# A change to a kernel

A Trainium2 kernel in raw Bass. Each change is traced through the code before it is run; then its result is given, and at the end why.

## The inputs

From the reference program:

~~~python
D_MODEL = 1024
BATCH = 1
SEQ = 128
DEPTH = 2
DEC_BATCH = 1
DEC_SEQ = 512
PAST_LEN = 128
GRID_W = 64
HEAD_DIM = 64
NA_HEADS = 8
NA_WIDTH = NA_HEADS * HEAD_DIM
FNET_GROUPS = 4
FNET_GROUP_DIM = 128
FNET_WIDTH = FNET_GROUPS * FNET_GROUP_DIM
WIN_ROWS = 8
WIN_COLS = 16
D_FF = 2816
N_SUB = 3
N_MOD = 3 * N_SUB
IN_WIDTH = 3 * NA_WIDTH + FNET_WIDTH + 2 * D_MODEL
Q_BLOCK = 128
ATTN_SCALE = HEAD_DIM ** -0.5
ALPHA = (2 * DEPTH) ** 0.25
BETA = (8 * DEPTH) ** -0.25
LN_EPS = 1e-5
NEG_INF = -1e30
kernel_name = 'hybrid_fnet_natten_macaron_deepnorm_step'
_drawn_inputs = setup_inputs
def setup_inputs(seed: int = 0) -> dict:
    key = jax.random.key(seed)
    ks = jax.random.split(key, 20)
    nrm = lambda k_, shape, s: jax.random.normal(k_, shape, jnp.float32) * s
    return {
        'x_prompt': nrm(ks[0], (BATCH, SEQ, D_MODEL), 1.0),
        'x_sample': nrm(ks[1], (DEC_BATCH, DEC_SEQ, D_MODEL), 1.0),
        'cache_k': nrm(ks[2], (DEC_BATCH, DEPTH, NA_HEADS, PAST_LEN, HEAD_DIM), 1.0),
        'cache_v': nrm(ks[3], (DEC_BATCH, DEPTH, NA_HEADS, PAST_LEN, HEAD_DIM), 1.0),
        'c': nrm(ks[4], (DEC_BATCH, D_MODEL), 1.0),
        'c_ctx': nrm(ks[5], (D_MODEL,), 1.0),
        'w_ada': nrm(ks[6], (DEPTH, D_MODEL, N_MOD * D_MODEL), 0.5 * D_MODEL ** -0.5),
        'b_ada': nrm(ks[7], (DEPTH, N_MOD * D_MODEL), 0.01),
        'ln_g': 1.0 + nrm(ks[8], (DEPTH, N_SUB, D_MODEL), 0.01),
        'ln_b': nrm(ks[9], (DEPTH, N_SUB, D_MODEL), 0.01),
        'w_ff1_up': nrm(ks[10], (DEPTH, D_MODEL, 2 * D_FF), D_MODEL ** -0.5),
        'w_ff1_down': nrm(ks[11], (DEPTH, D_FF, D_MODEL), BETA * D_FF ** -0.5),
        'w_in': nrm(ks[12], (DEPTH, D_MODEL, IN_WIDTH), D_MODEL ** -0.5),
        'rpb': nrm(ks[13], (DEPTH, NA_HEADS, 2 * WIN_ROWS - 1, 2 * WIN_COLS - 1), 0.02),
        'w_fourier': nrm(ks[14], (DEPTH, FNET_WIDTH, D_MODEL), BETA * FNET_WIDTH ** -0.5),
        'w_na_out': nrm(ks[15], (DEPTH, NA_WIDTH, D_MODEL), BETA * NA_WIDTH ** -0.5),
        'w_out': nrm(ks[16], (DEPTH, D_MODEL, D_MODEL), BETA * D_MODEL ** -0.5),
        'w_ff2_up': nrm(ks[17], (DEPTH, D_MODEL, 2 * D_FF), D_MODEL ** -0.5),
        'w_ff2_down': nrm(ks[18], (DEPTH, D_FF, D_MODEL), BETA * D_FF ** -0.5),
    }
def setup_inputs(seed=0):
    import zlib
    import numpy as np
    out = dict(_drawn_inputs(seed))
    spreads = {}
    factors = {'cache_k': 8.0, 'cache_v': 8.0, 'b_ada': 4.264, 'rpb': 8.0, 'w_na_out': 3.68}
    for name, (base, spread) in spreads.items():
        noise = np.random.default_rng([zlib.crc32(name.encode()), seed]).standard_normal(out[name].shape)
        drawn = base * np.exp(spread * noise) if base else spread * noise
        out[name] = __import__('jax').numpy.asarray(drawn.astype(out[name].dtype))
    for name, factor in factors.items():
        out[name] = (out[name] * factor).astype(out[name].dtype)
    return out
~~~

## The kernel

This version passes the check below. Parts that the changes do not touch are left out, as marked.

~~~python
import numpy as np
from contextlib import ExitStack
import concourse.bass as bass
import concourse.mybir as mybir
F32 = mybir.dt.float32
F32R = mybir.dt.float32r
BF16 = mybir.dt.bfloat16
ALU = mybir.AluOpType
ACT = mybir.ActivationFunctionType
AX_X = mybir.AxisListType.X
P = 128
D = 1024
KD = D // P
DEPTH = 2
LAT, CTX = 512, 128
T = LAT + CTX
HT = T // 2
# ... lines 18 to 38 left out
LAST_CUT = 384
LAST_SEGS = (((0, LAST_CUT, 0),), ((LAST_CUT, LAT, 0), (LAT, T, 1)))
ADA_SUB = 3 * KD
TILES = 92
USES = 199
PIECES = 11
OPERANDS = (("part", 0), ("sum", 0), ("sum", 1), ("part", 1), ("sum", 2), ("sum", 3), ("part", 3))
SEVEN = 16
# ... lines 47 to 56 left out
    def __init__(self, sem, per_layer, first=0):
        self.sem, self.per_layer, self.first = sem, per_layer, first
        self.base, self.n = first, 0
    def at(self, back=0):
        return self.base + (self.n - back)
    def next(self, k=1):
        self.n += k
        return self.at()
# ... lines 65 to 78 left out
def build(nc, a):
    ctx = ExitStack()
    with ctx:
        def sb(name, shape, dt=F32):
            return ctx.enter_context(nc.sbuf_tensor(name, shape, dt))
        def sem(name):
            return ctx.enter_context(nc.semaphore(name))
        X = sb("X", [P, KD, T])
        u0 = -(-nc.sbuf_base // 32) * 32
        Uh = sb("Uh", [P, KD, T], F32R)
        Ul = sb("Ul", [P, KD, T], F32R)
        sums_at = [nc.alloc_sbuf_tensor_at(f"sums{i}", [P, KD, T], F32, offset=u0 + i * 4 * KD * T) for i in range(2)]
        w_raw = sb("w_raw", [P, 2, 16, P])
        w_hi = sb("w_hi", [P, 2, 16, P], F32R)
        w_lo = sb("w_lo", [P, 2, 16, P], F32R)
        ada_w = sb("ada_w", [P, 2, D])
        junk = sb("junk", [P, D], BF16)
        csilu = sb("csilu", [P, 2, D])
# ... lines 97 to 103 stand in the diff
        lnb0 = sb("lnb0", [P, DEPTH * 3 * KD])
        bada = sb("bada", [P, (1 + DEPTH * 3) * ADA_SUB])
        mods = [sb(f"mods{s}", [P, 2, ADA_SUB]) for s in range(3)]
        acc4 = sb("acc4", [P, 2, 2])
        lnm = sb("lnm", [P, 2, 2, KD])
        epsc = sb("epsc", [P, 1])
        zone_bytes = 92288
        z0 = -(-nc.sbuf_base // 32) * 32
        sb("zone", [P, zone_bytes // 4 + 8])
        def at(name, off, shape, dt=F32):
            size = 4 * int(np.prod(shape[1:]))
            assert off + size <= zone_bytes, (name, off + size)
            return nc.alloc_sbuf_tensor_at(name, shape, dt, offset=z0 + off)
        Hh = at("Hh", 51200, [P, 8, T], F32R)
        Hl = at("Hl", 71680, [P, 8, T], F32R)
        sg = at("sg", 0, [P, 2, HT])
        hf = at("hf", 2560, [P, 2, HT])
        std = at("std", 33280, [P, 2, HT])
        u32 = at("u32", 35840, [P, 8, HT])
        u32_first = at("u32_first", 0, [P, 4, HT])
        def u32_of(h, k):
            return u32[:, 2 * (k % 4) + k // 4 if h else k % 4, :]
        def u32_opening(h, k):
            return u32_of(1, k) if h else u32_first[:, k % 4, :]
# ... lines 128 to 133 stand in the diff
        last_sq = (at("last_sq0", 35840, [P, 4, LAST_CUT]), at("last_sq1", 51200, [P, KD, T - LAST_CUT]))
        def last_cols(h):
            return slice(LAST_CUT * h, T if h else LAST_CUT)
        def last_width(h):
            return T - LAST_CUT if h else LAST_CUT
        def spare(name, hi, lo):
            return at(name + "_hi", hi, [P, 16, P], F32R), at(name + "_lo", lo, [P, 16, P], F32R)
        spare_f = spare("spare_f", 5120, 13312)
        snaps = at("snaps", 5120, [P, 4, HT])
        Th = at("Th", 10240, [P, 4, 4, HT], F32R)
        Tl = at("Tl", 30720, [P, 4, 4, HT], F32R)
        def token_split(x, k):
            return x[:, (0, 1, 3, 2)[k], :, :]
# ... lines 147 to 165 left out
        u_rows = nc.alloc_sbuf_tensor_at("u_rows", [P, 2 * KD, T], F32R, offset=u0)
        def kept_block(w, j):
            hi, lo = w
            if lo is None:
                c = HT + (j % 2) * P
                return hi[:, j, :], u_rows[:, KD * (j // 8) + (j // 2) % 4, c:c + P]
            return hi[:, j, :], lo[:, j, :]
# ... lines 173 to 179 left out
        first_w = [at(f"first_w{i}", off, [P, D])[:, :] for i, off in enumerate(
# ... lines 181 to 211 left out
        def bank(u, b, lo, hi, p0=0, p1=P):
            return psum[p0:p1, 2 * (u % 4) + b, lo:hi]
# ... lines 214 to 223 left out
        def turned(i, lo, hi):
            return psum[:, 2 + i % 2, lo:hi]
# ... lines 226 to 264 left out
        s_fu = sem("first_u_rounded")
        s_scaled = sem("x_scaled")
        s_init = sem("constants_ready")
        s_full = sem("psum_full")
        s_free = sem("psum_free")
        s_func = sem("function_done")
        s_h = sem("hidden_ready")
        s_dve = sem("vector_step")
        s_mods = sem("mods_ready")
        s_u32 = sem("modulated")
        s_u = sem("u_ready")
        s_mean = sem("mean_ready")
        s_xc = sem("centred")
        s_sq = sem("squared")
# ... lines 279 to 284 stand in the diff
        s_std = sem("deviation_ready")
        s_xn = sem("normed")
        s_y = sem("post_norm_done")
        s_att = sem("attention_inputs")
        s_max = sem("max_ready")
        s_sc = sem("scores_ready")
        s_exp = sem("exp_done")
        s_o = sem("head_output_ready")
        s_scl = sem("probs_scaled")
        s_fhi = sem("fourier_piece_rounded")
        s_of = sem("head_output_stored")
        s_fill = sem("fourier_piece_ready")
        s_fev = sem("fourier_piece_stored")
        s_pt = sem("probs_transposed")
# ... lines 299 to 323 left out
        def make(which, **other):
            per = dict(PER_LAYER)
            sems = dict(
                tile=s_wstart, use=s_free, full=s_full, func=s_func, h=s_h, mods=s_mods, u32=s_u32,
                sum=s_sum, added=s_added, sqsum=s_sqsum, var=s_var, std=s_std, u=s_u, mean=s_mean, xc=s_xc, sq=s_sq, xn=s_xn, y=s_y, att=s_att, max=s_max, scl=s_scl,
                sc=s_sc, exp=s_exp, of=s_of, fill=s_fill, fev=s_fev, fhi=s_fhi, pt=s_pt, ptc=s_ptc, o=s_o, mix=s_mix, mrg=s_mrg,
                kv=s_kv, ada=s_adone, dve=s_dve, wraw=s_wload[0], whi=s_whi, wsum=s_wsum,
                ophi=s_ophi, opsplit=s_opsplit, prod=s_prod, snap=s_snap, late=s_late, add=s_add, hsum=s_hsum, hhi=s_hhi,
                tsum=s_tsum, thi=s_thi, tlow=s_tlow)
            first = dict(use=4, tile=1, ada=1, u=2 * KD, u32=2 * KD, mrg=4, add=1) | other
            return {k: Count(sems[k], per[k], first.get(k, 0)) for k in which}
        @block.sync
        def _(sp):
            def chunks_of(k):
                for j in range(2):
# ... lines 339 to 341 left out
                    else:
                        sp.dma_start(first_w[2 * k + j], a["ada"][j * KD + k]).then_inc(s_ada0[k], 16)
            def x_block(k):
                sp.dma_start(X[:, k, :], a["xT"][k]).then_inc(s_x[k], 16)
# ... lines 346 to 376 left out
            with sp.Fori(10, DEPTH * TILES // 2) as j:
# ... lines 378 to 380 left out
            for h in range(2):
                for k in range(KD):
                    cols = slice(LAST_CUT * h, T if h else LAST_CUT)
                    sp.wait_ge(s_y, DEPTH * PER_LAYER["y"] - 2 * KD + (h * KD + k + 1))
                    sp.dma_start(a["yT"][k][:, cols], X[:, k, cols]).then_inc(s_out, 16)
            sp.wait_ge(s_out, 16 * 2 * KD)
        @block.tensor
        def _(pe):
            C = make("tile use full h u mean sum sqsum var att sc max scl pt ptc o of fill fev mix mrg opsplit prod snap tlow".split(), u=0)
# ... lines 390 to 431 left out
                for k in range(nk):
                    if ready is not None:
                        ready(k)
                    wh, wl = tiles.block()
                    wh, wl = wh[:, 0, :], wl[:, 0, :]
                    for i, (out, mv) in enumerate(zip(outs, moving)):
                        rh, rl = mv(k)
                        m1 = pe.matmul(out, wh, rh, start=(k == 0), stop=False)
                        tiles.started(m1)
                        pe.matmul(out, wh, rl, start=False, stop=False)
                        mm = pe.matmul(out, wl, rh, start=False, stop=(k == nk - 1))
                return mm
            def half(th, tl, h):
# ... lines 445 to 456 stand in the diff
            half_no = [0]
            def down_halves(nk, mh, ml, ready, spares):
                kept = []
                for h in range(2):
                    for pair in range(KD // 2):
                        u = next_use()
                        if (h, pair) == (1, 0):
                            un = next_use()
                        for b in range(2):
                            n = 2 * pair + b
                            for k in range(nk):
                                if n == 0:
                                    ready(h, k)
                                t, j = divmod(n * nk + k, 16)
                                if t == len(kept):
                                    kept.append(take(spares[t - 2] if t >= 2 else None))
                                wh, wl = kept_block(kept[t], j)
                                rh, rl = half(mh, ml, h)(k)
                                out = bank(u, b, 0, HT)
                                m1 = pe.matmul(out, wh, rh, start=(k == 0), stop=False)
                                if j == 0 and (t > 0) == (h == 1):
# ... lines 478 to 486 stand in the diff
                pe.wait_ge(s_sum, C["sum"].next())
                mm = pe.matmul(bank(u, 0, 0, last_width(h)), ones[:, :], last_total[:, last_cols(h)], start=True,
                               stop=(h == 0))
                if h == 1:
                    pe.wait_ge(s_lastx, 2)
                    mm = pe.matmul(bank(u, 0, 0, last_width(h)), ones[:, :], X[:, KD - 1, last_cols(h)], start=False,
                                   stop=True)
                mm.then_inc(s_mean, 1)
                C["mean"].next()
            def last_variance(u, h):
                out = bank(u, 1, 0, last_width(h))
                if h == 0:
                    pe.wait_ge(s_sqsum, C["sqsum"].next())
                    mm = pe.matmul(out, ones[:, :], last_sqtotal[:, last_cols(h)], start=True, stop=True)
                else:
                    for i in range(3):
                        pe.wait_ge(s_lastadd, i + 1)
                        pe.matmul(out, ones[:, :], last_sq[1][:, 2 * i, :], start=(i == 0), stop=False)
                    C["sqsum"].next()
                    for i in range(2):
                        pe.wait_ge(s_sq, DEPTH * PER_LAYER["sq"] - 1 + i)
                        mm = pe.matmul(out, ones[:, :], last_sq[1][:, KD - 2 + i, :], start=False, stop=(i == 1))
                mm.then_inc(s_var, 1)
                C["var"].next()
            def last_down(nk, mh, ml, ready, spares):
                kept = []
                for h in range(2):
                    for pair in range(KD // 2):
                        u = next_use()
                        if (h, pair) == (1, 0):
                            un = next_use()
                        for b in range(2):
                            n = 2 * pair + b
                            for k in range(nk):
                                if n == 0:
                                    ready(h, k)
                                t, j = divmod(n * nk + k, 16)
                                if t == len(kept):
                                    kept.append(take(spares[t - 2] if t >= 2 else None))
                                wh, wl = kept_block(kept[t], j)
                                rh, rl = mh[:, k, last_cols(h)], ml[:, k, last_cols(h)]
                                out = bank(u, b, 0, last_width(h))
# ... lines 529 to 665 left out
            def seven_products(i):
# ... lines 667 to 671 left out
                for _ in range(2):
# ... lines 673 to 677 left out
                    for j, (out, mv, start, copied) in enumerate(order):
                        if copied:
                            pe.wait_ge(s_snap, C["snap"].at(-copied))
                        if j < 6:
                            pe.wait_ge(s_opsplit, C["opsplit"].next())
# ... lines 683 to 685 left out
                        hi, lo = operand(w_hi, j, slot[0]), operand(w_lo, j, slot[0])
                        for k in range(4):
                            rh, rl = mv(k)
                            m1 = pe.matmul(out, hi[:, k, :], rh, start=(start and k == 0), stop=False,
# ... lines 690 to 692 left out
                            pe.matmul(out, hi[:, k, :], rl, start=False, stop=False, skip_group_check=not start)
# ... lines 694 to 698 left out
            def ffn(pending, last=False):
# ... lines 700 to 703 left out
                for group, size in enumerate(GROUPS):
# ... lines 705 to 722 left out
                    else:
# ... lines 724 to 726 left out
                        over(pe, size // 2, [(tile, 2), (use, 4), (C["prod"], 14), (C["opsplit"], 12), (C["snap"], 8)],
# ... lines 728 to 995 left out
        def _(act):
            C = make("use full func mods u32 u xc sq added var std xn y att max exp pt ptc o of fill fhi mrg ada kv wraw whi wsum prod snap late add hsum tsum".split())
            use = C["use"]
            w_slot, raw_slot = [0], [0]
            def round_tile(back=0, spare=None):
                r = raw_slot[0]
                raw_slot[0] ^= 1
                if r == 0:
                    C["wraw"].next(16)
                act.wait_ge(s_wload[r], C["wraw"].at())
                C["whi"].next()
                act.wait_ge(s_wstart, C["whi"].at(back))
                if spare is None:
                    hi = w_hi[:, w_slot[0], :, :]
                    w_slot[0] ^= 1
                else:
                    hi = spare[0][:, :, :]
                act.activation(hi, w_raw[:, r, :, :], ACT.Copy).then_inc(s_whi, 1)
            op_raw = [0]
            def round_operand(j):
                if j == 0:
# ... lines 1017 to 1019 left out
                    if r == 0:
                        C["wraw"].next(16)
                    act.wait_ge(s_wload[r], C["wraw"].at())
                    C["whi"].next()
                if OPERANDS[j][0] == "sum":
                    act.wait_ge(s_wsum, C["wsum"].next())
                act.activation(two_rows(operand(w_hi, j, w_slot[0])), operand_source(op_raw[0], j), ACT.Copy)\
                    .then_inc(s_ophi if j < 6 else s_whi, 1)
            def first_operands():
                act.wait_ge(s_wstart, C["whi"].at(-1))
                for j in range(4):
                    round_operand(j)
            def other_operands():
                act.wait_ge(s_wstart, C["whi"].at(-1))
# ... lines 1034 to 1106 left out
            def load_ada(chunk, s):
                act.dma_start(ada_w[:, s, :], a["ada"][chunk]).then_inc(s_aload[s], 16)
            def ada_pair():
                for s in (1, 0):
                    c = C["ada"].at()
# ... lines 1112 to 1115 left out
                    C["ada"].next()
            def last_squares(h):
                for k in range(KD):
                    act.wait_ge(s_xc, C["xc"].next())
                    if h == 0 and k >= 4:
                        act.wait_ge(s_added, C["added"].next())
                    slot = k % 4 if h == 0 else k
                    act.activation(last_sq[h][:, slot, :], X[:, k, last_cols(h)], ACT.Square).then_inc(s_sq, 1)
                    C["sq"].next()
                C["added"].next(2 if h == 0 else KD - 2)
            def last_deviation(u, h):
                act.wait_ge(s_var, C["var"].next())
                act.activation(last_std[:, last_cols(h)], bank(u, 1, 0, last_width(h)), ACT.Sqrt, bias=epsc[:, 0:1])                    .then_inc(s_std, 1)
# ... lines 1129 to 1131 left out
            def last_finish(l, s, h):
                for k in range(KD):
# ... lines 1134 to 1136 left out
                    x = X[:, k, last_cols(h)]
# ... lines 1138 to 1157 left out
            def squares(h):
                for k in range(KD):
                    act.wait_ge(s_xc, C["xc"].next())
                    if k >= 4:
                        act.wait_ge(s_added, C["added"].next())
                    act.activation(sq[:, k % 4, :], X[:, k, h * HT:(h + 1) * HT], ACT.Square).then_inc(s_sq, 1)
                    C["sq"].next()
                C["added"].next(2)
# ... lines 1166 to 1171 left out
            def finish(l, s, h, between=None):
                for k in range(KD):
                    act.wait_ge(s_xn, C["xn"].next())
                    C["u32"].next()
                    if (l, s) != (DEPTH - 1, 2):
                        act.wait_ge(s_u, C["u"].at() + (KD if h else k - 3))
                        for lo, hi, v in SEGS[h]:
                            i = act.activation(u32_of(h, k)[:, lo - h * HT:hi - h * HT], X[:, k, lo:hi], ACT.Identity,
# ... lines 1180 to 1183 left out
                    act.activation(X[:, k, h * HT:(h + 1) * HT], X[:, k, h * HT:(h + 1) * HT], ACT.Identity,
# ... lines 1185 to 1234 left out
            def opening():
                def first_input(h, k):
# ... lines 1237 to 1242 left out
                    for lo, hi, v in SEGS[h]:
                        q = act.activation(u32_opening(h, k)[:, lo - h * HT:hi - h * HT], X[:, k, lo:hi],
# ... lines 1245 to 1249 left out
                def scale_block(k):
                    act.activation(X[:, k, :], X[:, k, :], ACT.Copy, scale=ALPHA).then_inc(s_scaled, 1)
# ... lines 1252 to 1353 left out
            def round_piece(f):
                act.wait_ge(s_fill, C["fill"].next())
                if f < 5:
                    hi, src = Fh[:, f, :], piece_out(f, 256)
                elif f in (5, 6):
                    hi, src = PWh[:, f - 5, :], piece_out(f, LAT)
                elif f == 9:
                    hi, src = CXh[:, :, :], piece_out(f, LAT).rearrange("p (g n) -> p g n", g=2)
                else:
                    return
                act.activation(hi, src, ACT.Copy).then_inc(s_fhi, 1)
# ... lines 1365 to 1390 left out
            def mixing(l):
# ... lines 1392 to 1439 left out
                over(act, 2, [(use, 16), (C["full"], 16), (C["func"], 8), (C["mrg"], 8), (C["ada"], 8),
                              (C["wraw"], 48), (C["whi"], 6)], gates, act_met)
# ... lines 1442 to 1449 left out
            act.wait_ge(s_aload[0], (DEPTH * 3 * ADA_SUB // 2 + 1) * 16)
        @block.vector
        def _(dve):
            C = make("use full func h mods u32 u mean sum sq sqsum added std xc xn att kv max sc exp scl of fhi fill fev pt o mix mrg ada dve whi ophi opsplit wsum prod snap late add hsum hhi tsum thi tlow".split())
# ... lines 1454 to 1456 left out
            def low_tile(spare=None):
                r = raw_slot[0]
                raw_slot[0] ^= 1
                if spare is None:
                    hi, lo = w_hi[:, w_slot[0], :, :], w_lo[:, w_slot[0], :, :]
                    w_slot[0] ^= 1
                elif spare[1] is not None:
                    hi, lo = [w[:, :, :] for w in spare]
                dve.wait_ge(s_whi, C["whi"].next())
                if spare is not None and spare[1] is None:
                    lo = u_rows[:, :, HT:HT + 256].rearrange("p (a b) n -> p a b n", a=2)[:, :, 0:4, :]
                    dve.tensor_tensor(lo, in_rows(w_raw[:, r, :, :]), in_rows(spare[0][:, :, :]).bitcast(F32),
                                      ALU.subtract).then_inc(s_wsplit, 1)
                else:
                    dve.tensor_tensor(lo, w_raw[:, r, :, :], hi.bitcast(F32), ALU.subtract).then_inc(s_wsplit, 1)
            op_raw = [0]
            def low_operand(j):
# ... lines 1474 to 1476 left out
                if j < 6:
                    dve.wait_ge(s_ophi, C["ophi"].next())
                    C["opsplit"].next()
                else:
                    dve.wait_ge(s_whi, C["whi"].next())
                dve.tensor_tensor(two_rows(operand(w_lo, j, w_slot[0])), operand_source(op_raw[0], j),
                                  two_rows(operand(w_hi, j, w_slot[0])).bitcast(F32), ALU.subtract)\
                    .then_inc(s_opsplit if j < 6 else s_wsplit, 1)
            def weight_sums():
                r = op_raw[0]
                dve.wait_ge(s_opsplit, C["opsplit"].at())
                mark(dve.tensor_tensor(part_sum(0), part(r, 2), part(r, 3), ALU.add), "wsum")
                dve.wait_ge(s_wsum, C["wsum"].at())
                mark(dve.tensor_tensor(part_sum(1), part_sum(0), part(r, 0), ALU.subtract), "wsum")
                mark(dve.tensor_tensor(part_sum(2), part(r, 0), part(r, 2), ALU.subtract), "wsum")
                dve.wait_ge(s_wsum, C["wsum"].at(1))
                mark(dve.tensor_tensor(part_sum(3), part(r, 1), part_sum(1), ALU.subtract), "wsum")
# ... lines 1494 to 1498 left out
            def token_sums(k):
# ... lines 1500 to 1502 left out
                def done(out, a, b, op, after=None):
                    if after is not None:
                        dve.wait_ge(s_tsum, after)
                    mark(dve.tensor_tensor(out, a, b, op), "tsum")
# ... lines 1507 to 1510 left out
                n1 = done(t1, u12, h11, ALU.subtract)
                done(t3, u22, u12, ALU.subtract)
                n1 = done(t1, t1, l11, ALU.subtract, n1)
                n2 = done(t2, u22, t1, ALU.subtract, n1)
                n4 = done(t4, h21, t2, ALU.subtract, n2)
                done(t4, t4, l21, ALU.add, n4)
            def split_token_sums(k):
                dve.wait_ge(s_thi, C["thi"].next())
                C["tlow"].next()
                dve.tensor_tensor(token_split(Tl, k), snaps[:, :, :], token_split(Th, k).bitcast(F32), ALU.subtract)\
                    .then_inc(s_tlow, 1)
            def link(i):
                i.then_inc(s_dve, 1)
                dve.wait_ge(s_dve, C["dve"].next())
            def mark(i, name):
                i.then_inc(C[name].sem, 1)
                C[name].next()
# ... lines 1528 to 1531 left out
            def ada_pair(target, where, loaded, at=None):
                for s in range(2):
                    dve.wait_ge(s_aload[s], loaded)
                    link(dve.tensor_tensor_reduce(junk[:, :], ada_w[:, s, :], csilu[:, 0, :], 1.0, 0.0, ALU.mult,
# ... lines 1536 to 1539 left out
                    C["ada"].next()
                    dve.wait_ge(s_adone, C["ada"].at())
                link(dve.tensor_copy(target[:, :, bass.ds(where, 2)], acc4[:, :, :]))
            def finish_gate(m, q, weight):
                for v in range(2):
                    i = dve.tensor_tensor(m[:, v, 2 * KD:], m[:, v, 2 * KD:], bada[:, bass.ds(q, KD)], ALU.add)
                link(i)
                if weight != 1.0:
                    link(dve.tensor_scalar(m[:, :, 2 * KD:], m[:, :, 2 * KD:], weight, None, ALU.mult))
            def finish_mods(m, q, ln=None):
                for v in range(2):
                    i = dve.tensor_tensor(m[:, v, 0:2 * KD], m[:, v, 0:2 * KD], bada[:, bass.ds(q, 2 * KD)], ALU.add)
                link(i)
                i = dve.tensor_scalar(m[:, :, KD:2 * KD], m[:, :, KD:2 * KD], 1.0, None, ALU.add)
                if ln is not None:
                    link(i)
                    for v in range(2):
                        g, b = [t[:, bass.ds(ln, KD)] for t in (lng0, lnb0)]
                        dve.tensor_tensor(lnm[:, v, 0, :], m[:, v, KD:2 * KD], g, ALU.mult)
                        link(dve.tensor_tensor(lnm[:, v, 1, :], m[:, v, KD:2 * KD], b, ALU.mult))
                        i = dve.tensor_tensor(lnm[:, v, 1, :], lnm[:, v, 1, :], m[:, v, 0:KD], ALU.add)
                mark(i, "mods")
                dve.wait_ge(s_mods, C["mods"].at())
            def split_u(h, k):
                dve.wait_ge(s_u32, C["u32"].next())
                cols = slice(h * HT, (h + 1) * HT)
# ... lines 1566 to 1571 stand in the diff
                for b in range(2):
                    n = 2 * pair + b
                    for lo, hi, v in SEGS[h]:
                        x = X[:, n, lo:hi]
                        i = dve.scalar_tensor_tensor(x, bank(u, b, lo - h * HT, hi - h * HT),
                                                     m[:, v, 2 * KD + n:2 * KD + n + 1], x, ALU.mult, ALU.add)
                free(i)
                dve.wait_ge(s_free, use.at())
                x0, x1 = [X[:, 2 * pair + b, h * HT:(h + 1) * HT] for b in range(2)]
                if pair == 0:
# ... lines 1582 to 1592 stand in the diff
                def centred(k):
                    x = X[:, k, h * HT:(h + 1) * HT]
                    mark(dve.tensor_tensor(x, x, bank(u, 0, 0, HT), ALU.subtract), "xc")
                def add(k):
                    if k == 1:
                        C["sq"].next()
# ... lines 1599 to 1609 stand in the diff
                        add(k - 1)
                add(KD - 1)
            def normalise(h, between=None, last=False):
                dve.wait_ge(s_std, C["std"].next())
                free(dve.reciprocal(std[:, h, :], std[:, h, :]))
                dve.wait_ge(s_free, use.at())
                def normed(k):
                    x = X[:, k, h * HT:(h + 1) * HT]
                    mark(dve.tensor_tensor(x, x, std[:, h, :], ALU.mult), "xn")
                ahead = 2
                for k in range(ahead):
                    normed(k)
                for k in range(KD):
                    if k + ahead < KD:
# ... lines 1624 to 1650 left out
            def last_add(m, h, b, u):
                n = b
                for lo, hi, v in LAST_SEGS[h]:
                    x, c = X[:, n, lo:hi], last_cols(h).start
                    i = dve.scalar_tensor_tensor(x, bank(u, n % 2, lo - c, hi - c), m[:, v, 2 * KD + n:2 * KD + n + 1], x,
                                                 ALU.mult, ALU.add)
                return i
            def last_add_pair(m, h, pair):
                u, acc = use_no[0], last_total[:, last_cols(h)]
                x0, x1 = [X[:, 2 * pair + b, last_cols(h)] for b in range(2)]
                dve.wait_ge(s_full, C["full"].next())
                if (h, pair) == (1, KD // 2 - 1):
                    last_add(m, h, KD - 2, u).then_inc(s_lastx, 1)
                    dve.wait_ge(s_lastx, 1)
                    mark(dve.tensor_tensor(acc, acc, x0, ALU.add), "sum")
# ... lines 1666 to 1675 left out
                if pair == 0:
                    link(dve.tensor_tensor(acc, x0, x1, ALU.add))
                else:
                    link(dve.tensor_tensor(acc, acc, x0, ALU.add))
                    i = dve.tensor_tensor(acc, acc, x1, ALU.add)
                    if pair < KD // 2 - 1:
                        link(i)
                    else:
                        mark(i, "sum")
            def last_centre(u, h):
                acc = last_sqtotal[:, last_cols(h)]
                dve.wait_ge(s_mean, C["mean"].next())
                def centred(k):
                    x = X[:, k, last_cols(h)]
                    mark(dve.tensor_tensor(x, x, bank(u, 0, 0, last_width(h)), ALU.subtract), "xc")
                def add(k):
                    if k == 1:
                        C["sq"].next()
                    dve.wait_ge(s_sq, C["sq"].next())
                    if k > 1:
                        dve.wait_ge(s_added, C["added"].at())
                    i = dve.tensor_tensor(acc, last_sq[h][:, 0, :] if k == 1 else acc, last_sq[h][:, k % 4, :], ALU.add)
                    if k == KD - 1:
                        mark(i, "sqsum")
                    else:
                        mark(i, "added")
                def add_two(k):
                    dve.wait_ge(s_sq, C["sq"].at(-(k + 2)))
                    dve.tensor_tensor(last_sq[h][:, k, :], last_sq[h][:, k, :], last_sq[h][:, k + 1, :], ALU.add)                        .then_inc(s_lastadd, 1)
# ... lines 1705 to 1712 left out
                else:
                    C["sq"].next(KD)
                    C["added"].next(KD - 2)
                    C["sqsum"].next()
            def last_reciprocal(h):
                dve.wait_ge(s_std, C["std"].next())
                free(dve.reciprocal(last_std[:, last_cols(h)], last_std[:, last_cols(h)]))
                dve.wait_ge(s_free, use.at())
            def last_normed(h, ks):
                for k in ks:
                    x = X[:, k, last_cols(h)]
                    mark(dve.tensor_tensor(x, x, last_std[:, last_cols(h)], ALU.mult), "xn")
# ... lines 1725 to 1750 left out
            def down(m, n_of, count, ada, lows):
                for n in range(count):
                    if n % 2 == 0:
                        lows[n // 2]()
                    if n < len(ada):
                        ada[n]()
                    residual(m, n_of(n))
            def residual(m, n):
# ... lines 1759 to 1761 left out
                    for h in range(2):
                        for lo, hi, v in SEGS[h]:
                            x = X[:, bass.ds(n, 1), lo:hi].rearrange("p a n -> p (a n)")
                            g = m[:, v, bass.ds(n + 2 * KD, 1)]
                            i = dve.scalar_tensor_tensor(x, bank(u, h, lo - h * HT, hi - h * HT), g, x,
# ... lines 1767 to 1779 left out
            def down_loop(m, ada, counts):
                for i in range(2):
                    down(m, lambda n: i * 4 + n, 4, [ada] * counts[i],
# ... lines 1783 to 1789 left out
            def hidden(b, at, h):
# ... lines 1791 to 1794 left out
                link(dve.tensor_copy(hh, hf[:, b, :]))
                mark(dve.tensor_tensor(hl, hf[:, b, :], hh.bitcast(F32), ALU.subtract), "h")
            def evacuate(at, h):
                hidden(product(), at, h)
            def hidden_product(h):
                dve.wait_ge(s_func, C["func"].next())
                mark(dve.tensor_tensor(hf[:, h, :], sg[:, h, :], hf[:, h, :], ALU.mult), "hsum")
            def hidden_low(at, h):
                hh, hl = [t[:, at, h * HT:(h + 1) * HT] for t in (Hh, Hl)]
                dve.wait_ge(s_hhi, C["hhi"].next())
                mark(dve.tensor_tensor(hl, hf[:, h, :], hh.bitcast(F32), ALU.subtract), "h")
            def seven_products(at, operands):
# ... lines 1807 to 1812 left out
                mark(dve.tensor_tensor(hf[:, 0, :], snaps[:, 0, :], z, ALU.add), "add")
                dve.wait_ge(s_snap, C["snap"].at(-4))
                mark(dve.tensor_tensor(snaps[:, 3, :], snaps[:, 3, :], snaps[:, 1, :], ALU.add), "late")
# ... lines 1816 to 1821 left out
                mark(dve.tensor_tensor(hf[:, 1, :], snaps[:, 2, :], y, ALU.add), "add")
# ... lines 1823 to 1855 left out
            def opening(chunks):
# ... lines 1857 to 1864 left out
                def first_low(k):
                    for h in range(2):
                        cols = slice(h * HT, (h + 1) * HT)
                        dve.wait_ge(s_fu, 2 * k + h + 1)
                        dve.tensor_tensor(Ul[:, k, cols], u32_opening(h, k), Uh[:, k, cols].bitcast(F32),
                                          ALU.subtract).then_inc(s_u, 1)
# ... lines 1871 to 1923 left out
                dve.tensor_tensor(cst_l[:, :, :], cst[:, :, :], cst_h[:, :, :].bitcast(F32), ALU.subtract)\
# ... lines 1925 to 1930 left out
            def ffn(l, s):
                nxt = (s + 1) % 3
                base = C["ada"].n - l * (3 * ADA_SUB)
# ... lines 1934 to 1944 left out
                for group, size in enumerate(GROUPS):
                    done = EARLY * (group == 0)
                    if group == 0:
                        dve.wait_ge(s_wstart, l * TILES + (TILES - 33) * (s == 2) + EARLY + 2)
# ... lines 1949 to 1961 left out
                    if group == 0:
                        down_of_six(mods[s], next_pair, lambda: finish_gate(
                            mods[s], l * (3 * ADA_SUB) + (s * ADA_SUB + 2 * KD), 0.5))
                    if group == 1:
                        down_loop(mods[s], next_pair, DOWN_PAIRS)
                if s and l == DEPTH - 1:
                    last_sublayer(l, s, l * (3 * ADA_SUB) + (s + 1) * ADA_SUB, [spare_f, spare_g], [next_pair] * LATE_PAIRS)
                else:
                    last_products(l, s, l * (3 * ADA_SUB) + (s + 1) * ADA_SUB, [spare_f, spare_g], True, (0, 5),
                                  [next_pair] * LATE_PAIRS)
                assert chunk[0] == 3 * KD
            def loads(l, chunk, i):
                return (l * (3 * ADA_SUB) + (i * 2 + (chunk + 2))) * 8
            def attention(hh):
                bias_at = {}
                for n in range(STEPS + 2):
                    if 1 <= n <= STEPS:
# ... lines 1979 to 1982 left out
                        for b in units(n - 1):
                            dve.wait_ge(s_dve, C["dve"].at(1 - b % 2))
                            w = width(b)
                            mark(dve.tensor_scalar(pr[:, b % 4, 0:w], pr[:, b % 4, 0:w], stat[:, b % 8, 3:4], None,
# ... lines 1987 to 1989 left out
                    if n < STEPS:
                        for i in units(n):
# ... lines 1992 to 2001 left out
                            mark(dve.tensor_tensor_reduce(pr[:, i % 4, 0:w], scores(i, w), b, 1.0, BIG, ALU.add, ALU.min,
# ... lines 2003 to 2009 left out
                    for step in BIAS_STEPS.get(n, ()):
                        p, kind = divmod(step, 3)
                        for h in (2 * p, 2 * p + 1):
                            g = G[:, h, BIAS_OFF[kind] * ROWS:(BIAS_OFF[kind] + WCOLS) * ROWS]
                            slot = 2 * (step % 2) + h % 2
                            dve.tensor_tensor(bm[:, slot, 0:256], mask[:, kind, :], g, ALU.subtract).then_inc(s_dve, 1)
# ... lines 2016 to 2021 left out
            def store_piece(hh, f):
# ... lines 2023 to 2036 left out
                mark(i, "fev")
            def low_piece(src, hi, lo):
                dve.wait_ge(s_fhi, C["fhi"].next())
                return dve.tensor_tensor(lo, src, hi.bitcast(F32), ALU.subtract)
            def split_from(src, hi, lo):
                link(dve.tensor_copy(hi, src))
                return dve.tensor_tensor(lo, src, hi.bitcast(F32), ALU.subtract)
            def mirrored(y, even, odd, temp):
                link(dve.tensor_copy(temp, odd))
                dve.tensor_tensor(y[:, 8:260], even[:, 4:HALFW], temp[:, 4:HALFW], ALU.add)
                dve.tensor_tensor(y[:, 511:259:-1], even[:, 4:HALFW], temp[:, 4:HALFW], ALU.subtract)
                dve.tensor_tensor(y[:, 1:4], even[:, 1:4], temp[:, 1:4], ALU.add)
                dve.tensor_tensor(y[:, 7:4:-1], even[:, 1:4], temp[:, 1:4], ALU.subtract)
# ... lines 2050 to 2062 left out
            def low_query():
                r = raw_slot[0]
                raw_slot[0] ^= 1
                dve.wait_ge(s_whi, C["whi"].next())
                dve.tensor_tensor(query_lo[1][:, :, :], w_raw[:, r, 12:16, :], query_hi[:, 12:16, :].bitcast(F32),
                                  ALU.subtract)
                dve.tensor_tensor(query_lo[0][:, :, :], w_raw[:, r, 0:12, :], query_hi[:, 0:12, :].bitcast(F32),
                                  ALU.subtract).then_inc(s_wsplit, 1)
# ... lines 2071 to 2079 left out
            def mixing(l):
                def gate_pair(m):
                    ada_pair(mods[1], 2 * KD + 2 * m, loads(l, C["ada"].n - l * (3 * ADA_SUB), 0))
# ... lines 2083 to 2094 left out
                link(dve.memset(bm[:, :, 256:384], 0.0))
# ... lines 2096 to 2117 left out
                link(dve.tensor_copy(Yh[:, :, :], y32[:, :, :]))
                mark(dve.tensor_tensor(Yl[:, :, :], y32[:, :, :], Yh[:, :, :].bitcast(F32), ALU.subtract), "mix")
                base = C["ada"].n - l * (3 * ADA_SUB)
                def gates(i):
                    for pair in range(2):
# ... lines 2123 to 2135 left out
                        for m in range(2):
                            for h in range(2):
# ... lines 2138 to 2140 left out
                                dve.tensor_tensor(s[:, 0, :], s[:, 0, :], bank(u, 0, 0, HT), ALU.mult)
                                free(dve.tensor_tensor(s[:, 1, :], s[:, 1, :], bank(u, 1, 0, HT), ALU.mult))
                                dve.wait_ge(s_free, use.at())
                                mh, ml = [x[:, bass.ds(i * 4 + (pair * 2 + m), 1), h * HT:(h + 1) * HT]
                                          .rearrange("p a n -> p (a n)") for x in (Mh, Ml)]
                                link(dve.tensor_tensor(s[:, 0, :], s[:, 0, :], s[:, 1, :], ALU.add))
                                link(dve.tensor_copy(mh, s[:, 0, :]))
                                mark(dve.tensor_tensor(ml, s[:, 0, :], mh.bitcast(F32), ALU.subtract), "mrg")
                start = use_no[0]
                over(dve, 2, [(use, 16), (C["full"], 16), (C["func"], 8), (C["mrg"], 8), (C["ada"], 8),
                              (C["dve"], 16 + 12), (C["whi"], 6)], gates, dve_met)
                use_no[0] = start + 32
                finish_gate(mods[1], l * (3 * ADA_SUB) + (ADA_SUB + 2 * KD), 1.0)
                last_products(l, 1, l * (3 * ADA_SUB) + 2 * ADA_SUB, spare_o, True, (0, 5))
# ... lines 2155 to 2168 stand in the diff
PER_LAYER = dict(
# ... lines 2170 to 2176 stand in the diff
def weight_stream(w):
    deg = 2 * np.pi / LAT
    tok = (np.arange(LAT) % ROWS) * GRID_W + np.arange(LAT) // ROWS
    ang = deg * ((tok[:, None] * tok[None, :]) % LAT)
    wave = np.concatenate([np.cos(ang)[:, FREQS + [4]], np.sin(ang)[:, FREQS[1:]]], axis=1) / np.sqrt(LAT * P)
    wave = wave.astype(np.float32).reshape(4, P, LAT).transpose(1, 0, 2).reshape(P, 16, P)
    tiles = []
    def blocks(bs):
        for i in range(0, len(bs), 16):
            tiles.append(np.stack(bs[i:i + 16], axis=1))
    def ffn(up, dn):
        first = 0
        for size in GROUPS:
# ... lines 2190 to 2213 left out
    assert len(tiles) == DEPTH * TILES
# ... lines 2215 to 2232 left out
def arrays_of(x):
    lat = x["x_sample"][0].reshape(ROWS, GRID_W, D).transpose(1, 0, 2).reshape(LAT, D)
# ... lines 2235 to 2237 left out
    ada = x["w_ada"].transpose(0, 2, 1).reshape(DEPTH * 3 * ADA_SUB, P, D)
    ada_first = x["w_ada"][0][:, 0:FIRST_ADA * P].reshape(KD, P, FIRST_ADA, P).transpose(2, 1, 0, 3)
    ada_first = ada_first.reshape(2, KD, P, KD, P)[:, list(PE_BLOCKS)].reshape(2 * len(PE_BLOCKS), P, KD, P)
    bada = x["b_ada"].reshape(DEPTH * 3 * ADA_SUB, P)
    return {
# ... lines 2243 to 2247 left out
        "ada": np.concatenate([ada, np.zeros((FIRST_ADA + 1, P, D), np.float32)]),
        "bada": np.ascontiguousarray(np.concatenate([bada, np.zeros((ADA_SUB, P), np.float32)]).T),
# ... lines 2250 to 2262 left out
def outputs_of(r):
    y = np.asarray(r["yT"]).reshape(D, T).T
    y_s = y[:LAT].reshape(GRID_W, ROWS, D).transpose(1, 0, 2).reshape(1, LAT, D)
    y_p = y[LAT:].reshape(1, CTX, D)
# ... lines 2267 to 2279 left out
~~~

## The check

Each version is built for the chip and then run in the instruction-level simulator with its race detector on. The run must end, and the outputs must be finite and agree with the reference within bounds. A version can fail by a data race, a semaphore race, a deadlock, NaN or inf, wrong values, a read of memory that it has not written, or a refusal by the build. The simulator fills memory that was never written with NaN and refuses most reads of bytes that still belong to an earlier tile.

## Change 1, to the kernel above

~~~diff
--- before.py
+++ after.py
@@ -97,7 +97,9 @@
         cst_h = sb("cst_h", [P, 4, P], F32R)
         cst_l = sb("cst_l", [P, 4, P], F32R)
         ident = sb("ident", [P, P])
+        ones_at = -(-nc.sbuf_base // 32) * 32
         ones = sb("ones", [P, P])
+        ones_r = nc.alloc_sbuf_tensor_at("ones_r", [P, P], F32R, offset=ones_at)
         lng = sb("lng", [P, DEPTH * 3 * KD])
         lnb = sb("lnb", [P, DEPTH * 3 * KD])
         lng0 = sb("lng0", [P, DEPTH * 3 * KD])
@@ -128,6 +130,8 @@
         sq = at("sq", 40960, [P, 4, HT])
         total = at("total", 46080, [P, 2, HT])
         sqtotal = at("sqtotal", 48640, [P, 2, HT])
+        sum_hi = at("sum_hi", 33280, [P, 2, HT], F32R)
+        sum_lo = (at("total_lo", 46080, [P, 2, HT], F32R), at("sqtotal_lo", 48640, [P, 2, HT], F32R))
         last_std = at("last_std", 33280, [P, T])
         last_total = at("last_total", 46080, [P, T])
         last_sqtotal = at("last_sqtotal", 48640, [P, T])
@@ -279,6 +283,7 @@
         s_sum = sem("sum_ready")
         s_added = sem("square_added")
         s_sqsum = sem("square_sum_ready")
+        s_ones = sem("ones_set")
         s_lastadd = sem("last_squares_added")
         s_lastx = sem("last_block_ready")
         s_var = sem("variance_ready")
@@ -445,12 +450,14 @@
                 return lambda k: (th[:, k, h * HT:(h + 1) * HT], tl[:, k, h * HT:(h + 1) * HT])
             def mean_of(u):
                 pe.wait_ge(s_sum, C["sum"].next())
-                pe.matmul(bank(u, 0, 0, HT), ones[:, :], total[:, half_no[0], :], start=True,
+                pe.matmul(bank(u, 0, 0, HT), ones_r[:, :], sum_hi[:, half_no[0], :], start=True, stop=False)
+                pe.matmul(bank(u, 0, 0, HT), ones_r[:, :], sum_lo[0][:, half_no[0], :], start=False,
                           stop=True).then_inc(s_mean, 1)
                 C["mean"].next()
             def variance_of(u):
                 pe.wait_ge(s_sqsum, C["sqsum"].next())
-                pe.matmul(bank(u, 1, 0, HT), ones[:, :], sqtotal[:, half_no[0], :], start=True,
+                pe.matmul(bank(u, 1, 0, HT), ones_r[:, :], sum_hi[:, half_no[0], :], start=True, stop=False)
+                pe.matmul(bank(u, 1, 0, HT), ones_r[:, :], sum_lo[1][:, half_no[0], :], start=False,
                           stop=True).then_inc(s_var, 1)
                 C["var"].next()
                 half_no[0] ^= 1
@@ -478,9 +485,9 @@
                                     started(m1)
                                 pe.matmul(out, wh, rl, start=False, stop=False)
                                 mm = pe.matmul(out, wl, rh, start=False, stop=(k == nk - 1))
-                            if h == 1 and n == 0:
+                            if h == 1 and n == 1:
                                 mean_of(un)
-                            if h == 1 and n == 3:
+                            if h == 1 and n == 4:
                                 variance_of(un)
                         filled(mm)
             def last_mean(u, h):
@@ -1566,6 +1573,11 @@
                 link(dve.tensor_copy(Uh[:, k, cols], u32_of(h, k)))
                 mark(dve.tensor_tensor(Ul[:, k, cols], u32_of(h, k), Uh[:, k, cols].bitcast(F32),
                                        ALU.subtract), "u")
+            def split_sum(which, h, acc, x):
+                hi = sum_hi[:, h, :]
+                link(dve.tensor_tensor(hi, acc, x, ALU.add))
+                link(dve.tensor_tensor(acc, acc, hi.bitcast(F32), ALU.subtract))
+                return dve.tensor_tensor(sum_lo[which][:, h, :], acc, x, ALU.add)
             def add_pair(m, h, pair):
                 u, acc = use_no[0], total[:, h, :]
                 dve.wait_ge(s_full, C["full"].next())
@@ -1582,11 +1594,10 @@
                     link(dve.tensor_tensor(acc, x0, x1, ALU.add))
                 else:
                     link(dve.tensor_tensor(acc, acc, x0, ALU.add))
-                    i = dve.tensor_tensor(acc, acc, x1, ALU.add)
                     if pair < KD // 2 - 1:
-                        link(i)
+                        link(dve.tensor_tensor(acc, acc, x1, ALU.add))
                     else:
-                        mark(i, "sum")
+                        mark(split_sum(0, h, acc, x1), "sum")
             def centre(u, h):
                 acc = sqtotal[:, h, :]
                 dve.wait_ge(s_mean, C["mean"].next())
@@ -1599,11 +1610,10 @@
                     dve.wait_ge(s_sq, C["sq"].next())
                     if k > 1:
                         dve.wait_ge(s_added, C["added"].at())
-                    i = dve.tensor_tensor(acc, sq[:, 0, :] if k == 1 else acc, sq[:, k % 4, :], ALU.add)
                     if k == KD - 1:
-                        mark(i, "sqsum")
+                        mark(split_sum(1, h, acc, sq[:, k % 4, :]), "sqsum")
                     else:
-                        mark(i, "added")
+                        mark(dve.tensor_tensor(acc, sq[:, 0, :] if k == 1 else acc, sq[:, k % 4, :], ALU.add), "added")
                 for k in range(KD):
                     centred(k)
                     if k >= 2:
@@ -2155,14 +2165,16 @@
             dve.drain().then_inc(s_free, 4)
             dve.sem_inc(s_add, 1)
             dve.sem_inc(s_mrg, 4)
-            dve.memset(ones[:, :], 1.0 / D)
+            dve.memset(ones[:, :], 1.0 / D).then_inc(s_ones, 1)
+            dve.wait_ge(s_ones, 1)
+            dve.tensor_copy(ones_r[:, :], ones[:, :])
             dve.memset(mod_row[:, :, :], 0.0)
             dve.memset(epsc[:, :], LN_EPS).then_inc(s_init, 1)
             for l in range(DEPTH):
                 ffn(l, 0)
                 mixing(l)
                 ffn(l, 2)
-            C["dve"].next(2 * KD + 1)
+            C["dve"].next(2 * KD + 9)
             check_counts(C.values())
 NORMS = 3 * 2 * KD
 UNITS = HEADS * (QB + 1)
@@ -2170,7 +2182,7 @@
     tile=TILES, use=USES, full=USES - 6 - 4 * SEVEN, func=112, h=88, mods=3, u32=NORMS, u=NORMS, mean=6, sum=6, sqsum=6,
     added=6 * (KD - 2), var=6, std=6, xc=NORMS, sq=NORMS, xn=NORMS, y=NORMS, att=96, sc=UNITS, max=UNITS, exp=UNITS, scl=UNITS,
     pt=UNITS, ptc=UNITS, o=UNITS // 2, of=UNITS // 2, fill=2 * PIECES, fev=2 * PIECES, fhi=16, mix=1, mrg=2 * KD, kv=64,
-    ada=3 * ADA_SUB, dve=336, wraw=8 * TILES, whi=TILES, wsum=8 * SEVEN, ophi=12 * SEVEN, opsplit=12 * SEVEN,
+    ada=3 * ADA_SUB, dve=360, wraw=8 * TILES, whi=TILES, wsum=8 * SEVEN, ophi=12 * SEVEN, opsplit=12 * SEVEN,
     prod=14 * SEVEN, snap=8 * SEVEN, late=2 * SEVEN, hsum=4 * SEVEN, hhi=4 * SEVEN, add=4 * SEVEN, tsum=48, thi=8, tlow=8)
 def block(w, k, m):
     return w[k * P:(k + 1) * P, m * P:(m + 1) * P]
~~~

### Trace

1. Hunks in order.
 - `ones_r`: F32R view at `ones_at`, the address expected for `ones`.
 - `sum_hi`: zone bytes 33280..35840. `sum_lo`: 46080..48640 and 48640..51200, the bytes of `total` and `sqtotal`.
 - `s_ones`: new semaphore.
 - `mean_of`, `variance_of`: one F32 matmul becomes two F32R matmuls into bank 0 or bank 1 of the use.
 - `down_halves`: the half-0 statistics move from n=0 and 3 to n=1 and 4.
 - `split_sum`: three DVE adds or subtracts with two `link`s, used by `add_pair` and `centre`.
 - Start: `ones` memset, wait, `tensor_copy` to `ones_r`. Counts: `2 * KD + 9`, `dve=360`.

2. Does `ones_r` cover exactly `ones`? The tensors printed before it have per-partition sizes that are multiples of 32: X 20480 bytes, w_raw 16384, junk 2048, `cst_h` 2048, `ident` 512. `u0` relies on the same rounding with no slack before `Uh`. Rounding therefore moves nothing, `ones_r` spans the same 512 bytes, and `lng` is not touched. No bytes are added beyond what `ones` held.

3. Who writes `ones_r` before PE reads it? `dve.memset(ones...)` increments `s_ones` to 1, `dve.wait_ge(s_ones, 1)` holds the queue, then `tensor_copy` writes F32R in place. The value 1/1024 is a power of two, so rounding keeps it, and the later F32 reads in `last_mean` and `last_variance` see the same number. The publishing increment remains on the `epsc` memset, issued after the copy. The Trainium skill states that VectorE's queue is strict FIFO, and the next op is held behind the pipeline flush; the copy sits where the plain memset sat relative to `s_init`. `s_ones` has one increment and one wait.

4. Is `split_sum` right numerically? With S = acc + x: `hi` = S rounded to F32R, `acc` becomes acc − hi, and the last add gives (acc − hi) + x, the remainder. hi + lo restores S closely, and both products with 1/1024 scale exactly. The first `link` orders `hi` before its read; the second orders `acc` before the last add. `sum_lo` overlays `acc` element for element, so the last add is in place at equal addresses. No 2-port mode applies to `tensor_tensor`, as the Trainium skill says, so the half-offset hazard does not arise. All operands are in SBUF and cover 128 partitions.

5. Do the inputs of `split_sum` stay put? In `add_pair`, x1 is X block 7 of that half, which nothing modifies until `centred`, itself behind `s_mean`. In `centre`, k=7 uses `sq[:, 3, :]`. ACT next writes slot 3 in a later half, after an `xc` that DVE issues later. The k=7 path still passes `dve.wait_ge(s_added, C["added"].at())` first. The k==1 special source is needed only for k=1, which takes the other branch.

6. `sum_hi` is used twice per half; does the second write overtake the first read? For h=0: `split_sum(0,0)` marks `sum`; PE waits on it, runs two matmuls, and the second raises `s_mean`. `centre` begins with `dve.wait_ge(s_mean, ...)`, so the square split writes `sum_hi[:, 0]` only after both reads. The Trainium skill states that matmuls complete in program order, so the increment on the second covers the first.

7. `sum_hi` is also `std`. Can ACT's deviation land while PE still reads? The printed `last_deviation` form waits on `s_var`; the ordinary one is left out, but it consumes the variance bank, and `s_var` is raised by the second variance matmul. Its write to `std[:, h, :]` therefore follows both reads. `std[:, h]` is then read by DVE's reciprocal and `normed`; the following sublayer's `split_sum(0, h)` comes behind `link` waits that DVE passes after those reads. Halves occupy 33280..34560 and 34560..35840, so half 1's sum does not touch half 0's deviation.

8. These bytes are now written earlier than `std` was. What may live there? `Tl` spans 30720..51200 and contains 33280; `total` at 46080 is inside `Tl` too and is already written from pair 0 of half 0, earlier than `sum_hi`. `u32` begins at 35840 and `sq` at 40960. `spare_f` ends at 21504. The addresses of `spare_g` and `spare_o` are left out; spares (t ≥ 2) are still needed at n=4 and later in half 1, when `std[:, 0]` could already be written before the change, so they cannot share its half-0 bytes. `sum_hi[:, 1]` is written after the `full` of the last pair, when all down products are done. No overlap shows.

9. Does moving PE's statistics create a cycle? Uses in order: (0,3), (1,0), un, (1,1), (1,2). At n=1 PE waits `s_sum`, which DVE marks after `full` of (0,3). Before n=4, `next_use` for (1,2) takes over the slot of (0,3) among four; DVE freed that in `add_pair(0, 3)` before marking `sum`. So PE reaches n=4 needing nothing that depends on the variance. Its wait on `s_sqsum` needs only mean, centring and squares, while tiles started meanwhile (nk=8: t=1 at n=2, t=2 at n=4) release waiters sooner than before relative to the variance. `filled(mm)` is attached to the saved down matmul, so `full` of (1,0) does not depend on `mean_of`. No cycle follows.

10. PSUM: `mean_of(un)` comes after the n=1 group has stopped, `variance_of(un)` after n=4 stopped. Mean uses bank 2·(un%4), variance the next bank; `start=True` then `start=False` adds hi and lo. 320 fp32 columns fit a 512-column bank. Each group opens with its own clear, in banks no open group shares.

11. Counts. Two links per split, two splits per half, two halves, three sublayers: 24 per layer, 336 + 24 = 360. The last sublayer uses `last_add_pair` and `last_centre`, which have no split: 8 absent, and 2·KD+1 becomes 2·KD+9. The `over` loop's `(C["dve"], 16 + 12)` covers gate code, where no split occurs. `attention` waits relative to `C["dve"]`. The numbers agree.

12. Forecast: no fault was found. The riskiest access is `sum_hi` over `std`; `dve.wait_ge(s_mean, ...)` closes its second write and `s_var` the ACT overwrite. Remaining doubt lies in the unprinted `last_products` and spare addresses. The version is expected to pass.

Verdict before the run: it passes the check (chance of passing: 86 in 100).

### Result

The version read memory that it had not written, or went out of bounds.

~~~text
RuntimeError: Attempt to read data for sbuf tensor ones (id: 20) accessed memory that's potentially conflicting with
  - ones_r_51 (line 102, 
~~~

## Trying a fix

The message says that a read through `ones` met bytes that now belong to `ones_r`; the text is cut after `(line 102,`, so the reading instruction is not shown. At the start DVE fills `ones`, then `dve.tensor_copy(ones_r[:, :], ones[:, :])` writes the same 512 bytes per partition under the other tensor. Every later read through `ones` is refused, whatever value the bytes hold. `last_mean` and `last_variance` contain four such reads; step 3 compared only the values. The line that set it off is the overlaid allocation of `ones_r`. A repair can leave one owner for all reads after the copy. Making `ones` an F32 view of `ones_r` mends the four printed reads and any left-out one, and needs no further bytes. A separate source tensor serves the memset and the rounding copy alone.

~~~diff
--- before.py
+++ after.py
@@ -99,6 +99,7 @@
         ident = sb("ident", [P, P])
         ones_at = -(-nc.sbuf_base // 32) * 32
-        ones = sb("ones", [P, P])
-        ones_r = nc.alloc_sbuf_tensor_at("ones_r", [P, P], F32R, offset=ones_at)
+        ones_r = sb("ones_r", [P, P], F32R)
+        ones = ones_r[:, :].bitcast(F32)
+        ones_source = nc.alloc_sbuf_tensor_at("ones_source", [P, P], F32, offset=ones_at)
         lng = sb("lng", [P, DEPTH * 3 * KD])
         lnb = sb("lnb", [P, DEPTH * 3 * KD])
@@ -2166,7 +2167,7 @@
             dve.sem_inc(s_add, 1)
             dve.sem_inc(s_mrg, 4)
-            dve.memset(ones[:, :], 1.0 / D).then_inc(s_ones, 1)
+            dve.memset(ones_source[:, :], 1.0 / D).then_inc(s_ones, 1)
             dve.wait_ge(s_ones, 1)
-            dve.tensor_copy(ones_r[:, :], ones[:, :])
+            dve.tensor_copy(ones_r[:, :], ones_source[:, :])
             dve.memset(mod_row[:, :, :], 0.0)
             dve.memset(epsc[:, :], LN_EPS).then_inc(s_init, 1)
~~~

After the copy no instruction names `ones_source`, and every read through `ones` or `ones_r` goes to the tensor that wrote the bytes last. The F32 view keeps 1/1024, and no count or space total changes. The new risks are slicing an already bitcast pattern and the copy between two tensors on equal bytes, which the failing version already built. Statistics faults in left-out code could still have been hidden, so the estimate stays below certainty. Chance of passing: 77 in 100.

The patched version passed the check.

The run confirms that reads through a view of `ones_r` satisfy the check. The patch only quiets it: address, bytes and order are the same, so a chip, on which the patched version was not run, would read the same. It gives up nothing of the change. "The four printed reads" is false: `last_mean` has two matmul calls on `ones`, `last_variance` three, so five. Whether left-out lines read `ones` is a guess.

## Why change 1 failed

The deciding rule comes from the check: bytes belong to the tensor that last wrote them, and most reads under another name are refused even if the value is the same. Before the change nothing else owned the bytes of `ones`, so its readers needed no care. The in-place copy stays in the patched version, so its own read is not the fault. By the code a chip would read 1/1024 either way.

The trace in hindsight. Step 3 met the faulty place and closed it wrongly: "the later F32 reads in `last_mean` and `last_variance` see the same number". It never asked under which name the bytes were last written. The check's refusal of a read of bytes that still belong to an earlier tile, set beside the copy and the unchanged operands, would have pointed to the failure. The kernel's own `.bitcast(F32)` on F32R tensors shows the way to change dtype under one name.

Step 3 also leaned on the pipeline flush. The Trainium skill says that this flush is no data-visibility fence, and that an op which is not held starts earlier. The patched version keeps that ordering.

Step 12 named `sum_hi` over `std` as the riskiest access and overlooked `ones_r`. The count in step 11, 336 + 24 = 360, holds.

To carry over. When a change adds a second tensor name over live bytes and writes through it, list every later read by the old name that no new write under the old name precedes: this simulator refuses most such reads even where the value is identical.
